# A change to a kernel

A Trainium2 kernel in raw Bass. Each change is traced through the code before it is run; then its result is given, and at the end why.

## The inputs

From the reference program:

~~~python
D_MODEL = 1024
BATCH = 1
SEQ = 512
DEPTH = 1
CONV_W = D_MODEL // 2
N_HEADS = 8
HEAD_DIM = (D_MODEL - CONV_W) // N_HEADS
ATTN_W = N_HEADS * HEAD_DIM
IN_COLS = 3 * CONV_W + 3 * ATTN_W
CONV_K = 3
D_FF = 2816
PLE_DIM = 256
DILATED_PAIRS = ((128, 1), (512, 4), (2048, 16))
BLOCK = 128
EPS = 1e-6
MIX_WIDTH = D_MODEL
A_HEADS = 4
A_DV = MIX_WIDTH // 2 // A_HEADS
A_DK = A_DV // 2
B_HEADS = 4
B_DV = MIX_WIDTH // 2 // B_HEADS
B_DK = B_DV // 2
A_QK = A_HEADS * A_DK
A_V = A_HEADS * A_DV
B_QK = B_HEADS * B_DK
B_V = B_HEADS * B_DV
GLA_RANK = 16
GLA_GATE_TEMP = 16.0
CONV_W_2 = 3
CHUNK = 64
IN_WIDTHS = (2 * A_QK, A_V, A_V, 4 * A_HEADS, B_QK, B_QK, B_V, B_V, 2 * GLA_RANK)
IN_COLS_2 = 2 * A_QK + A_V + A_V + 4 * A_HEADS + B_QK + B_QK + B_V + B_V + 2 * GLA_RANK
_drawn_inputs = setup_inputs
def setup_inputs(seed=0):
    out = dict(first_inputs(seed))
    for name, value in second_inputs(seed + 1).items():
        if name != "x":
            out[name + "_2"] = value
    return out
def setup_inputs(seed=0):
    import zlib
    import numpy as np
    out = dict(_drawn_inputs(seed))
    spreads = {}
    factors = {'conv_b': 7.12,
     'ffn_conv_b': 8.0,
     'g_ple': 6.096,
     'mlstm_conv_b_2': 4.954,
     'mlstm_norm_2': 3.201,
     'gla_b_2': 34.865,
     'ffn_conv_b_2': 6.084,
     'gla_norm_2': 5.644}
    for name, (base, spread) in spreads.items():
        noise = np.random.default_rng([zlib.crc32(name.encode()), seed]).standard_normal(out[name].shape)
        drawn = base * np.exp(spread * noise) if base else spread * noise
        out[name] = __import__('jax').numpy.asarray(drawn.astype(out[name].dtype))
    for name, factor in factors.items():
        out[name] = (out[name] * factor).astype(out[name].dtype)
    return out
~~~

## The kernel

This version passes the check below. Parts that the changes do not touch are left out, as marked.

~~~python
from contextlib import ExitStack
import concourse.bass as bass
from concourse import mybir
F32 = mybir.dt.float32
F32R = mybir.dt.float32r
ALU = mybir.AluOpType
ACT = mybir.ActivationFunctionType
P = 128
T = 512
NT = T // P
D = 1024
DK = D // P
DFF = 2816
FC = DFF // P
CW = 512
CK = CW // P
H1 = 8
HD = 64
H2 = 4
DV = 128
UW = 8 * P
NS = 6
EPS = 1e-6
# ... lines 24 to 37 left out
NPRM = _param_columns()
class Stage:
    def __init__(self, sem, base):
        self.sem = sem
        self.base = base
UNITS = {}
# ... lines 44 to 49 left out
        UNITS[name] = (at, n)
# ... lines 51 to 55 left out
WB = 4
def tokens(j, n=1):
    return slice(j * P, (j + n) * P)
def build(nc, dram, out):
    ctx = ExitStack()
    with ctx:
        base = [(nc.sbuf_base + 63) // 64 * 64]
        def put(name, shape, dt, at=None):
            size = 4
            for s in shape[1:]:
                size *= s
            if at is None:
                at = base[0]
                base[0] += (size + 31) // 32 * 32
            return nc.alloc_sbuf_tensor_at(name, shape, dt, offset=at)
        KB = 1024
        X = put("X", [P, DK, T], F32)
# ... lines 73 to 76 left out
        AH = put("AH", [P, DK, T], F32R)
        AL = put("AL", [P, DK, T], F32R)
        WL_at = base[0]
        RAW = put("RAW", [P, NS, UW], F32)
        WL = put("WL", [P, NS, UW], F32R, WL_at)
        WH = put("WH", [P, NS, UW], F32R)
        TMP_at = base[0]
        TMP = put("TMP", [P, 4, T], F32)
        PAD = put("PAD", [P, 2, T + 2], F32)
        ACC = put("ACC", [P, T], F32)
        SQ = put("SQ", [P, 2, T], F32)
        RS = put("RS", [P, T], F32)
        PRM = put("PRM", [P, NPRM], F32)
        CST = put("CST", [P, 3, P], F32)
        COL = put("COL", [P, 256], F32)
# ... lines 92 to 97 left out
        IDENT, INVD, BONE = (CST[:, i, :] for i in range(3))
        YH = put("YH", [P, DK, T], F32R, S_at)
        YL = put("YL", [P, DK, T], F32R, S_at + 16 * KB)
# ... lines 101 to 108 left out
        RC = COL[:, 252:256]
# ... lines 110 to 120 left out
        YB = put("YB", [P, H2, T], F32, R + 8 * KB)
# ... lines 122 to 133 left out
        YM = put("YM", [P, H2, T], F32, R + 24 * KB)
        ROWS = put("ROWS", [P, 4, T], F32, VA_at)
        WT = put("WT", [P, 2, 2, T], F32, R + 36 * KB)
        MIX = put("MIX", [P, DK, T], F32, S_at + 32 * KB)
        MIX2 = put("MIX2", [P, DK, T], F32, A_at)
        PS = ctx.enter_context(nc.psum_tensor("PS", [P, 8, T], F32))
        CUMP = PS[:, 2:4, :]
        pb = [PS[:, i, :] for i in range(8)]
        def sem(name):
            return ctx.enter_context(nc.semaphore(name))
        def prm(name, i=0, rows=slice(0, P)):
            return PRM[rows, PCOLS[name] + i:PCOLS[name] + i + 1]
# ... lines 146 to 150 left out
        def ge(eng, s, v, more=0):
            if isinstance(s, Stage):
                s, more = s.sem, more + s.base
            eng.wait_ge(s, v + more)
        def wait(eng, s, i, per, v):
# ... lines 156 to 165 left out
        def conv_source(m):
            return pb[CBANK[m]] if m < 2 else TMP[:, m - 2, :]
# ... lines 168 to 172 left out
        MROWS = (PAD[0:8, 1, 0:T], SQ[0:8, 0, :])
        EPS_C, EPS64_C, ONE_C = prm("eps", 0), prm("eps", 1), prm("eps", 2)
        s_raw = [sem(f"s_raw{i}") for i in range(NS)]
        s_hi = sem("s_hi")
        s_split = sem("s_split")
        s_used = sem("s_used")
        s_xin = [sem(f"s_xin{i}") for i in range(4)]
        s_prm = sem("s_prm")
        s_cst = sem("s_cst")
        s_bt = sem("s_bt")
        s_out = sem("s_out")
        s_pad = sem("s_pad")
        s_vc = sem("s_vc")
# ... lines 186 to 197 stand in the diff
        s_cuf, s_cx, s_c0, s_yc, s_ycsq, s_ycacc, s_ycms, s_ycsd, s_yn, s_yl = (
            sem(f"s_{w}") for w in ("cuf", "cx", "c0", "yc", "ycsq", "ycacc", "ycms", "ycsd", "yn", "yl"))
        s_s, s_sc, s_nm, s_e, s_pt, s_ptc, s_pv, s_ya, s_yss, s_yan, s_yt, s_yh = (
            sem(f"s_{w}") for w in ("s", "sc", "nm", "e", "pt", "ptc", "pv", "ya", "yss", "yan", "yt", "yh"))
        s_ynh = sem("s_ynh")
        FS = {"ffn": {}, "ffn2": {}}
        for w in ("pad", "t1", "ta", "t3", "act", "up", "h", "sh", "sl"):
            s_chunk = sem(f"s_ffn_{w}")
            FS["ffn"][w], FS["ffn2"][w] = Stage(s_chunk, 0), Stage(s_chunk, FC)
        s_pin, s_ph, s_pl, s_pgt, s_sg, s_pm, s_ppj, s_pp = (
            sem(f"s_{w}") for w in ("pin", "ph", "pl", "pgt", "sg", "pm", "ppj", "pp"))
# ... lines 209 to 214 left out
        s_num = sem("s_num")
        s_nr, s_stkd, s_ymo = sem("s_nr"), sem("s_stkd"), sem("s_ymo")
        CBANK = (4, 5, 7, 6)
        s_ybr = sem("s_ybr")
        s_y2p = sem("s_y2p")
# ... lines 220 to 226 stand in the diff
            sem(f"s_{w}") for w in ("sel", "row", "rw8", "gabs", "stk", "stt", "cols", "dup", "msk", "gpr", "lax",
                                      "la", "xg", "lm"))
        s_vb, s_aof, s_dd, s_ee, s_lv, s_gs, s_gb, s_sad, s_sao, s_go, s_oc, s_ybq = (
            sem(f"s_{w}") for w in ("vb", "aof", "dd", "ee", "lv", "gs", "gb", "sad", "sao", "go", "oc", "ybq"))
        s_apad, s_a1, s_a3, s_aqk, s_br, s_va, s_zero = (
            sem(f"s_{w}") for w in ("apad", "a1", "a3", "aqk", "br", "va", "zero"))
        s_bc, s_ms2, s_ad, s_w, s_sw, s_mo, s_hb, s_hf, s_hst, s_gn, s_y2t, s_y2h, s_y2l = (
            sem(f"s_{w}") for w in ("bc", "ms2", "ad", "w", "sw", "mo", "hb", "hf", "hst", "gn", "y2t",
# ... lines 235 to 243 left out
        def _(sp):
            def load_x(k):
                sp.dma_start(X[:, k:k + 2, :], dram["x"][:, k:k + 2, :]).then_inc(s_xin[k // 2], 16)
            load_x(0)
            sp.dma_start(PRM[:], dram["params"]).then_inc(s_prm, 16)
            for u in range(NU):
                slot, width = u % NS, width_of(u)
                if u >= NS:
                    sp.wait_ge(s_used, u - NS + 1)
                sp.dma_start(RAW[:, slot, 0:width], dram["w"][u, :, 0:width]).then_inc(s_raw[slot], 16)
                if u < 3:
                    load_x(2 * u + 2)
                if u == 0:
# ... lines 257 to 263 stand in the diff
        @block.gpsimd
        def _(pool):
            def split(u):
                slot, width = u % NS, width_of(u)
                if u >= NS:
                    pool.wait_ge(s_used, u - NS + 1)
                pool.wait_ge(s_raw[slot], 16 * (u // NS + 1))
                nc.gpsimd.tensor_scalar(WH[:, slot, 0:width], RAW[:, slot, 0:width], 1.0, 1.0, ALU.mult, ALU.mult
                                        ).then_inc(s_hi, 1)
                pool.wait_ge(s_hi, u + 1)
                nc.gpsimd.tensor_tensor(WL[:, slot, 0:width], RAW[:, slot, 0:width],
                                        WH[:, slot, 0:width].bitcast(F32), ALU.subtract).then_inc(s_split, 1)
# ... lines 276 to 278 left out
            split_range(0, UNITS["wo"][0] + NS)
# ... lines 280 to 283 left out
            split_range(UNITS["wo"][0] + NS, UNITS["wo2"][0] + 4)
# ... lines 285 to 287 left out
                r = BSS[:, NT * h:NT * h + NT].rearrange("p (i o) -> p i o", o=1).to_broadcast([P, NT, DV])
                nc.gpsimd.tensor_tensor(y, y, r, ALU.mult).then_inc(s_ybr, 1)
            split_range(UNITS["wo2"][0] + 4, UNITS["wo2"][0] + NS)
            for m in range(H2):
                pool.wait_ge(s_y2h, m + 1)
# ... lines 293 to 305 stand in the diff
                nc.tensor.matmul(o, lh, rh, start=start, stop=False)
                nc.tensor.matmul(o, lh, rl, start=False, stop=False)
                return nc.tensor.matmul(o, ll, rh, start=False, stop=stop)
            def ready(u):
                pe.wait_ge(s_split, u + 1)
            def col_tiles(u, slots, tiles, o, hi, lo, each=None, start=True, stop=True):
                s = u % NS
                for n, k in zip(slots, tiles):
                    if each is not None:
                        ge(pe, each, k + 1)
                    c = tokens(n)
                    ins = mm3(o, WH[:, s, c], WL[:, s, c], hi[:, k, :], lo[:, k, :],
                              start and n == slots[0], stop and n == slots[-1])
                return ins
            def col_unit(u, o, hi, lo, each=None):
                return col_tiles(u, range(DK), range(DK), o, hi, lo, each)
            def side_by_side(u0, banks, hi, lo, each, before):
                for n in range(len(banks)):
                    ready(u0 + n)
# ... lines 325 to 337 stand in the diff
                    ge(pe, each, 2 * n + 2)
                for t in range(NT):
                    for kk in range(2):
                        k = 2 * n + kk
                        c = slice(kk * T, (kk + 1) * T)
                        ins = mm3(pb[banks + t], hi[:, k, tokens(t)], lo[:, k, tokens(t)], WH[:, s, c], WL[:, s, c],
                                  k == 0, k == DK - 1)
                return ins
            def statistic(n, with_columns=False, bank=6):
                ge(pe, s_acc[n], DK)
                ins = nc.tensor.matmul(pb[bank], INVD, ACC[:], start=True, stop=True)
                if with_columns:
                    for t in range(NT):
# ... lines 351 to 356 stand in the diff
                pe.wait_ge(s_zsq, u + 1)
                if u >= 2:
                    pe.wait_ge(s_hsd, u - 1)
                nc.tensor.matmul(pb[2 + u % 2], BONE, TMP[:, 2 + u % 2, :], start=True, stop=True
                                 ).then_inc(s_hms, 1)
            for u in range(8):
                ready(u0 + u)
                if u >= 2:
                    pe.wait_ge(s_z, u - 1)
                col_unit(u0 + u, pb[u % 2], AH, AL, s_gl["mix"] if u == 0 else None).then_inc(s_used, 1)
                if u == 0:
                    statistic("mix", True)
                if u >= 1:
                    head_sums(u - 1)
            for n in range(4):
                u = UNITS["v"][0] + n
                ready(u)
                if n == 0:
                    ge(pe, s_sd["mix"], 1)
                    pe.wait_ge(s_rcd, 1)
                row_unit(u, n, AH, AL).then_inc(s_used, 1)
# ... lines 378 to 409 left out
            for n in range(steps + 2):
                if n < steps:
                    score_step(n)
                    for t in range(3 * n, 3 * n + 3):
# ... lines 414 to 421 left out
                        ins = mm3(pb[cu % 2], WH[:, u % NS, tokens(k)], WL[:, u % NS, tokens(k)],
                                  AH[:, k, :], AL[:, k, :], k == 0, k == DK - 1)
# ... lines 424 to 429 left out
            pe.wait_ge(s_ycacc, CK)
            pe.wait_ge(s_cuf, 12)
            nc.tensor.matmul(pb[0], INVD, ACC[:], start=True, stop=True).then_inc(s_ycms, 1)
            def turn_attention():
                pe.wait_ge(s_ptc, steps)
                pe.wait_ge(s_ya, steps)
                for i in range(NT):
                    pe.wait_ge(s_yan, i + 1)
                    for b in range(CK):
                        ins = nc.tensor.transpose(pb[4 + b][:, tokens(i)], YA[:, i, tokens(b)], IDENT)
# ... lines 440 to 446 stand in the diff
                col_unit(UNITS["wo"][0] + m, pb[m % WB], YH, YL).then_inc(s_used, 1)
            def ffn(f, norm, down, free):
                S, u0 = FS[f], UNITS[f][0]
                def chunk(c, each=None):
                    for w, s in enumerate((S["pad"], S["up"])):
                        u = u0 + 2 * c + w
                        ready(u)
                        wait(pe, s, 0, 1, c - FB + 1)
                        col_unit(u, pb[2 * (c % FB) + w], AH, AL, each).then_inc(s_used, 1)
                        if each is not None and w == 0:
# ... lines 457 to 463 stand in the diff
                    chunk(1)
                for c in range(2, FC):
                    chunk(c)
                u0 = UNITS[down][0]
                def down_tile(m):
                    k0 = 0
                    wait(pe, free, 0, 1, m - 1)
                    for q, nt in enumerate(DOWN_TILES):
                        u = u0 + 4 * m + q
                        ready(u)
                        if q == 3 and m == 0:
                            ge(pe, S["sl"], FC)
# ... lines 476 to 479 left out
                ge(pe, S["sl"], FC - 1)
                for m in range(DK):
                    down_tile(m)
            ffn("ffn", "ffn", "down", s_x["ple"])
# ... lines 484 to 496 left out
            for m in range(DK):
# ... lines 498 to 503 left out
                col_unit(u, pb[m % 2], AH, AL, s_gl["ple"] if m == 0 else None).then_inc(s_used, 1)
# ... lines 505 to 513 left out
            def value_unit(name, n, k, each=None):
                u = UNITS[name][0] + n
                ready(u)
                row_unit(u, k, GH, GL, each=each).then_inc(s_used, 1)
# ... lines 518 to 523 left out
            col_unit(u, pb[1], GH, GL, s_gl["mix2"]).then_inc(s_used, 1)
# ... lines 525 to 649 left out
            def lstm_mix(n):
# ... lines 651 to 656 left out
                for d in range(2):
                    pe.wait_ge(s_sw, 2 * n + d + 1)
                    tiles = range(j, NT) if d == 0 else range(0, j + 1)
# ... lines 660 to 677 left out
            def turn_output(n):
# ... lines 679 to 687 left out
                src = YB[:, n, :] if n < H2 else YM[:, n - H2, :]
# ... lines 689 to 704 left out
            u0 = UNITS["wo2"][0]
            order = (4, 5, 6, 7, 0, 1, 2, 3)
            for n in range(WB):
                ready(u0 + n)
            for q, k in enumerate(order):
# ... lines 710 to 715 left out
                for n in range(WB):
                    s = (u0 + n) % NS
                    ins = mm3(pb[n], WH[:, s, tokens(k)], WL[:, s, tokens(k)], YH[:, k, :], YL[:, k, :],
                              q == 0, q == DK - 1)
                    if q == DK - 1:
                        ins.then_inc(s_used, 1)
            for m in range(WB, DK):
# ... lines 723 to 732 stand in the diff
            def link(ins):
                n_ac[0] += 1
                ins.then_inc(s_ac, 1)
                act.wait_ge(s_ac, n_ac[0])
            A = nc.scalar.activation
            def norm_tile(n, gain, i, per, j, hi, x=None, split=True):
                src = at(X, i, j, per) if x is None else x
                if split:
                    wait(act, s_x[n], i, per, j + 1)
# ... lines 742 to 747 stand in the diff
            act.wait_ge(s_prm, 16)
            for k in range(DK):
                if k % 2 == 0:
                    act.wait_ge(s_xin[k // 2], 16)
                A(AH[:, k, :], X[:, k, :], ACT.Copy, scale=prm("g_mix", k)).then_inc(s_gh["mix"].sem, 1)
                if k >= 2:
                    ge(act, s_acc["mix"], k - 1)
                A(SQ[:, k % 2, :], X[:, k, :], ACT.Square).then_inc(s_sq["mix"].sem, 1)
            norm_root("mix")
            A(RC, pb[7][:, 0:NT], ACT.Sqrt, bias=EPS_C).then_inc(s_rcd, 1)
            def head_root(u):
                act.wait_ge(s_hms, u + 1)
                q = u < CK
                A(SC[:, u % 2, :], pb[2 + u % 2], ACT.Sqrt, bias=EPS64_C if q else EPS_C,
                  scale=1.0 if q else 1.0 / HD).then_inc(s_hsd, 1)
            for u in range(8):
# ... lines 764 to 766 left out
                A(TMP[:, 2 + u % 2, :], TMP[:, u % 2, :], ACT.Square).then_inc(s_zsq, 1)
# ... lines 768 to 775 left out
            for t in range(NT):
                A(V[:, t, :], pb[4 + t], ACT.Copy, scale=RC[:, t:t + 1]).then_inc(s_v, 1)
# ... lines 778 to 786 left out
            def conv_square(j):
# ... lines 788 to 792 left out
                A(SQ[:, j % 2, :], YC[:, j, :], ACT.Square).then_inc(s_ycsq, 1)
            def attention_square(i):
                act.wait_ge(s_ya, H1 * (NT - i))
                A(TMP[:, 3, :], YA[:, i, :], ACT.Square, accum_out=YS[:, i:i + 1]).then_inc(s_yss, 1)
                act.wait_ge(s_yss, NT - i)
            steps = NT * H1
            for n in range(steps + 1):
# ... lines 800 to 804 left out
                if n >= 1:
# ... lines 806 to 810 left out
                    A(PT[:, m % 2, 0:w], pb[4 + m % 2][:, 0:w], ACT.Copy).then_inc(s_ptc, 1)
# ... lines 812 to 821 left out
            A(TMP[:, 3, :], pb[0], ACT.Sqrt, bias=EPS_C, scale=float(D) / CW).then_inc(s_ycsd, 1)
            for j in range(CK):
                act.wait_ge(s_yn, j + 1)
                A(YH[:, j, :], SC[:, j % 2, :], ACT.Copy).then_inc(s_ynh, 1)
            act.wait_ge(s_yt, 1)
            act.wait_ge(s_yl, CK)
            for b in range(CK):
                A(YH[:, CK + b, :], pb[4 + b], ACT.Copy, scale=prm("g_oa", b)).then_inc(s_yh, 1)
# ... lines 830 to 833 left out
            def ffn(f, norm, func, down):
                S = FS[f]
                norm_root(norm)
                def chunk(i, j):
                    wait(act, S["pad"], i, 2, j + 1)
                    wait(act, S["h"], i, 2, j - 1)
                    A(TMP[:, j, :], PAD[:, j, 0:T], ACT.Identity, bias=prm_at("fcb" + sfx, 0, i, 2, j),
                      scale=prm_at("fcw" + sfx, 0, i, 2, j)).then_inc(S["t1"].sem, 1)
                    wait(act, S["t3"], i, 2, j + 1)
                    A(TMP[:, j, :], TMP[:, j, :], func).then_inc(S["act"].sem, 1)
                    wait(act, S["h"], i, 2, j + 1)
                    A(at(SH, i, j, 2), TMP[:, 2 + j, :], ACT.Copy).then_inc(S["sh"].sem, 1)
# ... lines 846 to 848 left out
                u0 = UNITS[down][0]
                if f == "ffn":
                    ge(act, S["sl"], FC)
                    act.dma_start(PIN[:], dram["p"]).then_inc(s_pin, 16)
                    act.wait_ge(s_pin, 16)
                    for q in range(2):
                        A(PH[:, q, :], PIN[:, q, :], ACT.Copy).then_inc(s_ph, 1)
                def tile(i, j):
# ... lines 857 to 862 stand in the diff
                          ).then_inc(s_mix2, 1)
                for m in range(DK):
                    tile(m // 2, m % 2)
            ffn("ffn", "ffn", ACT.Silu, "down")
            for m in range(DK):
# ... lines 868 to 871 left out
                A(PP[:, m, :], pb[PBANK[m % 4]], ACT.Copy).then_inc(s_pp, 1)
                if m == 3:
                    norm_root("ple")
                    act.dma_start(SEL[64:96, 0:H2 * P], dram["gla_w"]).then_inc(s_sel, 16)
            for m in range(DK + 2):
                if m < DK:
                    act.wait_ge(s_pgt, m + 1)
                    A(SG[:, m, :], TMP[:, m % 2, :], ACT.Sigmoid).then_inc(s_sg, 1)
                if m >= 2:
                    norm_tile("mix2", "pre2", (m - 2) // 2, 2, m % 2, GH)
            norm_root("mix2", 2)
            A(RC, pb[3][:, 0:NT], ACT.Sqrt, bias=EPS_C).then_inc(s_rcd, 1)
# ... lines 884 to 886 left out
            def gate_abs(g):
                act.wait_ge(s_gm, g + 1)
                A(LOGS[g // 2][:, g % 2, :], pb[2 + g % 2], ACT.Abs, bias=prm("glab", g)).then_inc(s_gr, 1)
            def gate_exp(p):
                act.wait_ge(s_gr, 2 * (p + 1))
                A(LOGS[p], LOGS[p], ACT.Exp, scale=-1.0).then_inc(s_gx, 1)
            def gate_log(p):
                act.wait_ge(s_gx, p + 1)
                A(LOGS[p], LOGS[p], ACT.Ln, bias=ONE_C).then_inc(s_lax, 1)
            rows = slice(0, 8)
            act.wait_ge(s_row, 1)
            A(ROW[0], SQ[rows, 0, :], ACT.Identity, bias=prm("gib", 0, rows)).then_inc(s_gabs, 1)
# ... lines 899 to 905 left out
            A(ROW[2], ROW[2], ACT.Ln, bias=ONE_C[rows]).then_inc(s_rw8, 1)
            def stack_row():
                act.wait_ge(s_gabs, 2)
                A(STK[32:40, :], ROW[1], ACT.Copy).then_inc(s_stk, 1)
            def gate_columns():
                act.wait_ge(s_stt, 1)
                link(A(CG, pb[6].rearrange("p (t g r) -> p t g r", t=NT, g=4)[:, :, :, 0:8], ACT.Copy))
                A(CG[:, :, 2:4, :], CG[:, :, 2:4, :], ACT.Exp, scale=-1.0).then_inc(s_cols, 1)
            def keys_copied(p):
                act.wait_ge(s_dup, 2 * (p + 1))
                A(KQT[:, p, :, :], PS[:, 0:2, :], ACT.Copy).then_inc(s_kqc, 1)
            def sums_copied(p):
                act.wait_ge(s_xg, 2 * (p + 1))
                A(CUMP, XG[:], ACT.Copy).then_inc(s_xgc, 1)
# ... lines 920 to 923 left out
            for t in range(NT):
                A(VB[:, t, :], pb[4 + t], ACT.Copy, scale=RC[:, t:t + 1]).then_inc(s_vb, 1)
            def decay_step(p, l):
# ... lines 927 to 930 left out
                A(d[:, :, :, 1, :], d[:, :, :, 1, :], ACT.Exp, scale=1.0 / 16.0).then_inc(s_ee, 1)
            def conv_first_tap(m):
                dst = (AQ if m < 2 else AK)[:, m % 2, :]
                act.wait_ge(s_apad, m + 1)
                A(dst, conv_source(m), ACT.Identity, bias=prm("mcb", m), scale=prm("mcw", 4 + m)).then_inc(s_a1, 1)
# ... lines 936 to 939 left out
            def heads_out(p):
                act.wait_ge(s_go, NT * (p + 1))
                act.wait_ge(s_lv, NL * (p + 1))
                A(YB[:, 2 * p:2 * p + 2, :], PS[:, 6:8, :], ACT.Copy).then_inc(s_oc, 1)
            def far_copied(n):
# ... lines 945 to 947 left out
                A(SAB[:, n % 2, :, :], PS[:, 2:4, :], ACT.Copy).then_inc(s_sao, 1)
# ... lines 949 to 960 left out
            for t in range(NT):
                A(AO[:, t, :], pb[4 + t], ACT.Sigmoid, scale=RC[:, t:t + 1]).then_inc(s_aof, 1)
# ... lines 963 to 983 left out
            for t in range(NT):
                A(VA[:, t, :, 0:DV], pb[4 + t].rearrange("p (h c) -> p h c", h=H2), ACT.Copy,
                  scale=RC[:, t:t + 1]).then_inc(s_va, 1)
# ... lines 987 to 989 left out
            def high_gated(heads):
                for m in heads:
                    act.wait_ge(s_yg, m + 1)
                    A(YH[:, H2 + m, :], BR[:, m, :], ACT.Copy).then_inc(s_y2h, 1)
            def high_turned(heads):
                for m in heads:
                    act.wait_ge(s_y2t, H2 + m + 1)
                    A(YH[:, m, :], pb[TBANK[H2 + m]], ACT.Copy, scale=prm("mnorm", m)).then_inc(s_y2h, 1)
            def stabilisers_copied(h):
# ... lines 999 to 1004 left out
                for d in range(2):
                    A(STAB[h % 2][:, d, :], pb[d], ACT.Copy).then_inc(s_bcc, 1)
# ... lines 1007 to 1014 left out
            for n in range(NT * H2 + 1):
                if n < NT * H2:
# ... lines 1017 to 1019 left out
                    for d in range(2):
# ... lines 1021 to 1025 left out
                        A(WT[:, n % 2, d, tokens(j)], WT[:, n % 2, d, tokens(j)], ACT.Exp).then_inc(s_w, 1)
                    if j == 2 and h < H2 - 1:
                        stabilisers_copied(h + 1)
                if n and n % NT == 0:
# ... lines 1030 to 1033 left out
                    for b, c in ((0, 3), (1, 3), (2, 2)):
                        ins = A(NUM[:, 3 * b:3 * b + c, :].rearrange("p q c -> p (q c)"),
                                PS[:, 4 + b, 0:c * (DV + 1)], ACT.Copy)
# ... lines 1037 to 1039 left out
                if n == 6:
                    act.wait_ge(s_ybq, 1)
                    A(BSS, BSS, ACT.Sqrt, bias=EPS_C, scale=1.0 / DV).then_inc(s_gn, 1)
# ... lines 1043 to 1047 left out
            scaled_states(H2 - 1)
            act.wait_ge(s_ybq, 2)
            A(MSS, MSS, ACT.Sqrt, bias=EPS_C, scale=1.0 / DV).then_inc(s_gn, 1)
            high_turned(range(0, H2))
            for m in range(DK):
# ... lines 1053 to 1062 stand in the diff
            n_vc = [0]
            def link(ins):
                n_vc[0] += 1
                ins.then_inc(s_vc, 1)
                dve.wait_ge(s_vc, n_vc[0])
            def low(n, gain, i, per, j, hi, lo):
                wait(dve, s_gh[n], i, per, j + 1)
                V_.scalar_tensor_tensor(at(lo, i, j, per), at(X, i, j, per), prm_at(gain, 0, i, per, j),
                                        at(hi, i, j, per).bitcast(F32), ALU.mult, ALU.subtract
                                        ).then_inc(s_gl[n].sem, 1)
            def add_square(n, i, per, j):
                wait(dve, s_sq[n], i, per, j + 1)
                if i == 0 and j == 0:
                    V_.tensor_copy(ACC[:], SQ[:, 0, :]).then_inc(s_acc[n].sem, 1)
# ... lines 1077 to 1082 stand in the diff
                ge(dve, s_rs[n], 1)
                if columns:
                    dve.wait_ge(s_rcd, columns)
                    V_.reciprocal(RC, RC).then_inc(s_rc, 1)
            link(V_.memset(PAD[:], 0.0))
            dve.wait_ge(s_prm, 16)
            for k in range(DK):
                low("mix", "g_mix", k // 2, 2, k % 2, AH, AL)
                add_square("mix", k // 2, 2, k % 2)
            norm_reciprocal("mix", 1)
            gq = UNITS["qk"][0]
            def normed(u):
                dve.wait_ge(s_hsd, u + 1)
                r = SC[:, u % 2, :]
                link(V_.reciprocal(r, r))
                V_.scalar_tensor_tensor((QT if u < CK else KT)[:, u % CK, :], TMP[:, u % 2, :],
                                        prm("qg" if u < CK else "kg"), r, ALU.mult, ALU.mult).then_inc(s_qk, 1)
            for u in range(8):
# ... lines 1101 to 1105 left out
                V_.tensor_tensor(TMP[:, u % 2, :], pb[u % 2], RS[:], ALU.mult).then_inc(s_z, 1)
# ... lines 1107 to 1109 left out
            def conv_c(j):
                dve.wait_ge(s_used, uc + 3 * j + 1)
                V_.tensor_tensor(TMP[:, 0, :], pb[(3 * j) % 2], RS[:], ALU.mult).then_inc(s_cuf, 1)
            def conv_x(j):
                dve.wait_ge(s_used, uc + 3 * j + 2)
                V_.tensor_tensor(TMP[:, 1, :], pb[(3 * j + 1) % 2], RS[:], ALU.mult).then_inc(s_cuf, 1)
                dve.wait_ge(s_cuf, 3 * j + 2)
                V_.tensor_tensor(PAD[:, 0, 2:T + 2], TMP[:, 0, :], TMP[:, 1, :], ALU.mult).then_inc(s_cx, 1)
            def conv_b(j):
# ... lines 1119 to 1125 left out
                V_.tensor_tensor(YC[:, j, :], t, RS[:], ALU.mult).then_inc(s_yc, 1)
            def conv_sum(j):
                dve.wait_ge(s_ycsq, j + 1)
                if j == 0:
                    V_.tensor_copy(ACC[:], SQ[:, 0, :]).then_inc(s_ycacc, 1)
                else:
                    dve.wait_ge(s_ycacc, j)
                    V_.tensor_tensor(ACC[:], ACC[:], SQ[:, j % 2, :], ALU.add).then_inc(s_ycacc, 1)
# ... lines 1134 to 1142 left out
            for n in range(steps + 3):
                if n < steps:
# ... lines 1145 to 1149 left out
                    V_.tensor_tensor_reduce(SC[:, n % 2, 0:w], pb[2 + n % 2][:, 0:w], BT[:, h, T - w:T], 1.0, -3e38,
                                            ALU.add, ALU.max, MX[:, n:n + 1]).then_inc(s_sc, 1)
# ... lines 1152 to 1167 left out
            V_.reciprocal(YS, YS).then_inc(s_ysr, 1)
            dve.wait_ge(s_ycsd, 1)
            link(V_.reciprocal(TMP[:, 3, :], TMP[:, 3, :]))
            for j in range(CK):
                if j >= 2:
                    dve.wait_ge(s_yl, j - 1)
# ... lines 1174 to 1177 left out
                V_.tensor_tensor(YL[:, j, :], SC[:, j % 2, :], YH[:, j, :].bitcast(F32), ALU.subtract
                                 ).then_inc(s_yl, 1)
            for b in range(CK):
                dve.wait_ge(s_yh, b + 1)
                V_.scalar_tensor_tensor(YL[:, CK + b, :], pb[4 + b], prm("g_oa", b),
                                        YH[:, CK + b, :].bitcast(F32), ALU.mult, ALU.subtract).then_inc(s_yl, 1)
            for m in range(DK):
                dve.wait_ge(s_used, UNITS["wo"][0] + m + 1)
                V_.tensor_tensor(X[:, m, :], X[:, m, :], pb[m % WB], ALU.add).then_inc(s_x["ffn"].sem, 1)
# ... lines 1187 to 1191 left out
            def ffn(f, norm, down):
                S, u0 = FS[f], UNITS[f][0]
                sfx, o = ("", 2) if f == "ffn" else ("2", 1)
                norm_reciprocal(norm)
                def up(i, j):
                    wait(dve, s_used, i, 4, u0 + 2 * j + 2)
                    wait(dve, S["sl"], i, 2, j - 1)
                    V_.tensor_tensor(TMP[:, 2 + j, :], pb[2 * ((2 * i + j) % FB) + 1], RS[:], ALU.mult).then_inc(S["up"].sem, 1)
                def chunk(i, j):
                    wait(dve, s_used, i, 4, u0 + 2 * j + 1)
                    wait(dve, S["t3"], i, 2, j - 1)
                    V_.tensor_tensor(PAD[:, j, o:o + T], pb[2 * ((2 * i + j) % FB)], RS[:], ALU.mult).then_inc(S["pad"].sem, 1)
# ... lines 1204 to 1208 left out
                    V_.scalar_tensor_tensor(t, PAD[:, j, 1:T + 1], prm_at("fcw" + sfx, FC, i, 2, j), t,
                                            ALU.mult, ALU.add).then_inc(S["ta"].sem, 1)
                    wait(dve, S["ta"], i, 2, j + 1)
                    V_.scalar_tensor_tensor(t, PAD[:, j, 2:T + 2], prm_at("fcw" + sfx, 2 * FC, i, 2, j), t,
                                            ALU.mult, ALU.add).then_inc(S["t3"].sem, 1)
# ... lines 1214 to 1217 left out
                    V_.tensor_tensor(TMP[:, 2 + j, :], TMP[:, j, :], TMP[:, 2 + j, :], ALU.mult
                                     ).then_inc(S["h"].sem, 1)
                    wait(dve, S["sh"], i, 2, j + 1)
                    V_.tensor_tensor(at(SL, i, j, 2), TMP[:, 2 + j, :], at(SH, i, j, 2).bitcast(F32),
# ... lines 1222 to 1224 left out
                u0 = UNITS[down][0]
# ... lines 1226 to 1229 left out
                                         ).then_inc(s_pl, 1)
                def tile(i, j):
                    if f == "ffn":
                        wait(dve, s_used, i, 8, u0 + 4 * (j + 1))
                        V_.tensor_tensor(at(X, i, j, 2), at(X, i, j, 2), pb[4 + j], ALU.add
# ... lines 1235 to 1241 stand in the diff
            ffn("ffn", "ffn", "down")
            norm_reciprocal("ple")
            def g4(m):
                low("mix2", "pre2", m // 2, 2, m % 2, GH, GL)
                add_square("mix2", m // 2, 2, m % 2)
            dve.wait_ge(s_pp, DK)
            for m in range(DK + 2):
                if m < DK:
# ... lines 1250 to 1252 left out
                    V_.tensor_tensor(TMP[:, m % 2, :], pb[m % 2], RS[:], ALU.mult).then_inc(s_pgt, 1)
                if 1 <= m <= DK:
# ... lines 1255 to 1258 left out
                    V_.tensor_tensor(X[:, n, :], X[:, n, :], SG[:, n, :], ALU.add).then_inc(s_x["mix2"].sem, 1)
# ... lines 1260 to 1265 left out
            V_.tensor_tensor(SQ[:, 0, :], pb[1], RS[:], ALU.mult).then_inc(s_row, 1)
# ... lines 1267 to 1278 left out
            def gate_maxima():
# ... lines 1280 to 1285 left out
                V_.tensor_tensor(STK[96:104, :], BRV, MB, ALU.add).then_inc(s_stkd, 1)
            def key_projected(name, n):
                dve.wait_ge(s_used, UNITS[name][0] + n + 1)
                V_.tensor_tensor(pb[0], pb[0], RS[:], ALU.mult).then_inc(s_dup, 1)
            def query_projected(name, n):
                dve.wait_ge(s_used, UNITS[name][0] + n + 1)
                V_.scalar_tensor_tensor(pb[1], pb[1], 0.125, RS[:], ALU.mult, ALU.mult).then_inc(s_dup, 1)
            def cumulated(g):
# ... lines 1294 to 1299 left out
                if d == 0:
                    V_.tensor_tensor_scan(c, low, log, 0.0, ALU.add, ALU.subtract).then_inc(s_xg, 1)
                else:
                    V_.memset(c[:, 0:1], 0.0)
                    V_.tensor_tensor_scan(c[:, 1:T], low[:, 0:T - 1], log[:, 0:T - 1], 0.0,
                                          ALU.add, ALU.subtract).then_inc(s_xg, 1)
# ... lines 1306 to 1338 left out
            def conv_scaled(m):
                dve.wait_ge(s_used, unit_of(m) + 1)
                V_.tensor_tensor(conv_source(m), pb[CBANK[m]], RS[:], ALU.mult).then_inc(s_apad, 1)
            def conv_tapped(m):
# ... lines 1343 to 1347 left out
                V_.scalar_tensor_tensor(dst[:, 0:T - 1], x[:, 1:T], prm("mcw", 8 + m), dst[:, 0:T - 1],
                                        ALU.mult, ALU.add).then_inc(s_a3, 1)
            masked = TMP[:, 0:2, 0:7 * HD]
            def near_summed(n):
# ... lines 1352 to 1358 left out
                V_.tensor_reduce(near_sums(n), masked.rearrange("p h (m c) -> p h c m", c=HD),
                                 mybir.AxisListType.X, ALU.add).then_inc(s_nr, 1)
                dve.wait_ge(s_nr, n + 1)
            def gate_read(m):
                dve.wait_ge(s_used, UNITS["br"][0] + m + 1)
                V_.tensor_tensor(BR[:, m, :], pb[4 + m if m < 2 else 7], RS[:], ALU.mult).then_inc(s_brr, 1)
# ... lines 1365 to 1411 left out
            def exponents(n):
# ... lines 1413 to 1417 left out
                for d in range(2):
                    c = CG[:, j, d, h + H2 * d:h + H2 * d + 1]
                    V_.scalar_tensor_tensor(WT[:, n % 2, d, tokens(j)], STAB[h % 2][:, d, tokens(j)], c, NEG[:, d, :],
                                            ALU.add, ALU.add).then_inc(s_ad, 1)
# ... lines 1422 to 1430 left out
            def state_out(h):
# ... lines 1432 to 1438 left out
                V_.reciprocal(DN, DN).then_inc(s_hb, 1)
            def state_sum(h):
# ... lines 1441 to 1450 left out
                V_.tensor_tensor(y, y, AO[:, :, tokens(h)], ALU.mult).then_inc(s_ymo, 1)
# ... lines 1452 to 1457 left out
            def low_turned(heads):
                for m in heads:
                    dve.wait_ge(s_y2h, H2 + m + 1)
                    V_.scalar_tensor_tensor(YL[:, m, :], pb[TBANK[H2 + m]], prm("mnorm", m),
                                            YH[:, m, :].bitcast(F32), ALU.mult, ALU.subtract).then_inc(s_y2l, 1)
            for n in range(NT * H2 + 1):
# ... lines 1464 to 1473 left out
                if 1 <= n <= H2:
                    if n == 1:
                        dve.wait_ge(s_oc, 2)
                    ins = head_squares(YB, n - 1, BSS, TMP[:, 1, :])
                    if n < H2:
                        link(ins)
                    else:
                        ins.then_inc(s_ybq, 1)
                if n == 7:
                    dve.wait_ge(s_gn, 1)
                    V_.reciprocal(BSS, BSS).then_inc(s_bsr, 1)
# ... lines 1485 to 1488 left out
            dve.wait_ge(s_gn, 2)
            link(V_.reciprocal(MSS, MSS))
            gated(0)
            for h in range(H2):
# ... lines 1493 to 1504 stand in the diff
                    add_square("ffn2", (m - 1) // 2, 2, (m - 1) % 2)
# ... lines 1506 to 1519 stand in the diff
    consts[:, 0] = np.eye(P)
    consts[:, 1] = 1.0 / D
    consts[:, 2] = r[:, None] // HD == r[None] // HD
    dist = r[:, None] - np.arange(T)[None] + (T - P)
# ... lines 1524 to 1526 left out
    bias = (log[:, None] - slopes[None, :, None] * np.maximum(dist, 0)[:, None]).astype(np.float32)
    masks = np.zeros((P, 7, HD), np.float32)
    s, t = r[:, None] % HD, np.arange(HD)[None]
    for m, b in enumerate(SMALL[1:]):
        masks[:, m] = (s // (2 * b) == t // (2 * b)) & (s // b != t // b)
    masks[:, 6] = 2.0 * (s == t)
    sel = np.zeros((P, 8, P), np.float32)
    for i in range(8):
        sel[i, i] = -1.0
    neg = np.zeros((P, 2, P), np.float32)
    neg[:, 0] = np.where(r[:, None] <= r[None], 0.0, -1e30)
    neg[:, 1] = np.where(r[:, None] >= r[None], 0.0, -1e30)
    return consts, bias, masks.reshape(P, 7 * HD), sel.reshape(P, 8 * P), neg
# ... lines 1540 to 1553 left out
def _layout(np, a):
# ... lines 1555 to 1568 left out
    w = np.concatenate([
# ... lines 1570 to 1573 left out
        gate_up(g("ffn_w_gate_2"), g("ffn_w_up_2")), _down_units(np, g("ffn_w_down_2"))], axis=0)
    gw = np.zeros((32, 2, 2, P), w2.dtype)
    for d in range(2):
        gw[16 * d:16 * d + 16, :, d] = g("gla_w2_2")[d].reshape(16, 2, P)
    prm = np.zeros((P, NPRM), np.float32)
    def put(name, v, rows=slice(0, P)):
# ... lines 1580 to 1586 stand in the diff
                      ("fcb", "ffn_conv_b"), ("fcb2", "ffn_conv_b_2"), ("mnorm", "mlstm_norm_2"),
                      ("gnorm", "gla_norm_2")):
        put(name, cols(g(src).reshape(-1)))
    for name, src in (("cw", "conv_w"), ("mcw", "mlstm_conv_w_2"), ("fcw", "ffn_conv_w"), ("fcw2", "ffn_conv_w_2")):
        put(name, taps(g(src)))
# ... lines 1592 to 1597 left out
    return w, gw.reshape(32, H2 * P), prm
def kernel(**inputs):
# ... lines 1600 to 1603 left out
    w, gw, prm = _layout(np, a)
    consts, bias, masks, sel, neg = _masks(np)
    tiles = lambda v: np.ascontiguousarray(v.T.reshape(-1, P, T).transpose(1, 0, 2))
# ... lines 1607 to 1616 left out
~~~

## The check

Each version is built for the chip and then run in the instruction-level simulator with its race detector on. The run must end, and the outputs must be finite and agree with the reference within bounds. A version can fail by a data race, a semaphore race, a deadlock, NaN or inf, wrong values, a read of memory that it has not written, or a refusal by the build. The simulator fills memory that was never written with NaN and refuses most reads of bytes that still belong to an earlier tile. The race detector takes semaphore waits and drains, with what follows from them, as order. Queue order serves between TensorE's matmuls and transposes, except in the row-tile case below; on another engine it does not order a compute instruction's write after an earlier compute instruction's read, whatever the distance. It also counts as data races, when nothing orders them, two engines on one PSUM bank and 32-partition quadrant, reads included; two matmuls from different row tiles of one tiling mode into one bank and quadrant; and two Pool instructions in which different Q7 cores both read or both write the same 16 partitions, the cores being counted from each operand's start partition. A wait on an engine's compute instruction covers its earlier compute instructions. Most reads of SBUF or PSUM bytes last written under another tensor's name are refused, padding included.

## Change 1, to the kernel above

~~~diff
--- before.py
+++ after.py
@@ -186,12 +186,16 @@
         s_ac = sem("s_ac")
         ALL = ("mix", "ffn", "ple", "mix2", "post", "ffn2", "fpost")
         SPLIT = tuple(n for n in ALL if n not in ("post", "fpost"))
-        def stages(w, names, per):
-            s = sem(f"s_{w}")
-            return {n: Stage(s, per * i) for i, n in enumerate(names)}
+        LAST = ("post", "fpost")
+        def stages(w, names, per, fewer=()):
+            s, counts = sem(f"s_{w}"), [per - (n in fewer) for n in names]
+            return {n: Stage(s, sum(counts[:i])) for i, n in enumerate(names)}
         s_x = stages("x", ("ffn", "ple", "mix2", "ffn2", "fpost"), DK)
         s_gh, s_gl = stages("gh", SPLIT, DK), stages("gl", SPLIT, DK)
-        s_sq, s_acc = stages("sq", ALL, DK), stages("acc", ALL, DK)
+        s_sq, s_acc = stages("sq", ALL, DK), stages("acc", ALL, DK, LAST)
+        s_diag, s_bcast = stages("diag", LAST, 2), stages("bcast", LAST, 1)
+        s_adiag, s_xpool, s_half = stages("adiag", LAST, 2), sem("s_xpool"), sem("s_half")
+        RCOL, DIAG, RSP = COL[:, 248:252], RS.rearrange("p (t c) -> p t c", t=NT), pb[7]
         s_ms, s_sd, s_rs = stages("ms", ALL, 1), stages("sd", ALL, 1), stages("rs", ALL, 1)
         s_z, s_zsq, s_hms, s_hsd, s_qk = (sem(f"s_{w}") for w in ("z", "zsq", "hms", "hsd", "qk"))
         s_v, s_rc, s_rcd = sem("s_v"), sem("s_rc"), sem("s_rcd")
@@ -220,7 +224,7 @@
         STAB = (TMP[:, 2:4, :], STB)
         TBANK = (7, 7, 7, 7, 4, 5, 6, 7)
         s_mn = sem("s_mn")
-        OWN = 3
+        OWN = 4
         PBANK = (2, 3, 7, 1)
         s_mix, s_mix2, s_bcc = sem("s_mix"), sem("s_mix2"), sem("s_bcc")
         (s_sel, s_row, s_rw8, s_gabs, s_stk, s_stt, s_cols, s_dup, s_msk, s_gpr, s_lax, s_la, s_xg, s_lm) = (
@@ -257,7 +261,7 @@
                     sp.dma_start(CST[:], dram["consts"]).then_inc(s_cst, 16)
                 if u == 3:
                     sp.dma_start(BT[:], dram["bias"]).then_inc(s_bt, 16)
-            for k in range(DK):
+            for k in range(OWN):
                 ge(sp, s_x["fpost"], k + 1)
                 sp.dma_start(out[:, k, :], X[:, k, :]).then_inc(s_out, 16)
             sp.wait_ge(s_out, 16 * DK)
@@ -293,13 +297,10 @@
                 nc.gpsimd.tensor_tensor(YL[:, H2 + m, :], BR[:, m, :], YH[:, H2 + m, :].bitcast(F32),
                                         ALU.subtract).then_inc(s_y2p, 1)
             split_range(UNITS["wo2"][0] + NS, UNITS["ffn2"][0] + NS)
-            def over_rms(n, mix, done, tiles):
-                ge(pool, s_rs[n], 1)
-                pool.wait_ge(done, DK)
-                for m in tiles:
-                    nc.gpsimd.tensor_tensor(mix[:, m, :], mix[:, m, :], RS[:], ALU.mult).then_inc(s_mn, 1)
             split_range(UNITS["ffn2"][0] + NS, NU)
-            over_rms("fpost", MIX2, s_mix2, range(OWN, DK))
+            for m in range(OWN, DK):
+                pool.wait_ge(s_mn, m - OWN + 1)
+                nc.gpsimd.tensor_tensor(X[:, m, :], X[:, m, :], MIX2[:, m, :], ALU.add).then_inc(s_xpool, 1)
         @block.tensor
         def _(pe):
             def mm3(o, lh, ll, rh, rl, start, stop):
@@ -325,13 +326,18 @@
                 for k in range(DK):
                     if k in before:
                         before[k]()
-                    ge(pe, each, k + 1)
-                    for n, b in enumerate(banks):
-                        s = (u0 + n) % NS
-                        ins = mm3(pb[b], WH[:, s, tokens(k)], WL[:, s, tokens(k)], hi[:, k, :], lo[:, k, :],
-                                  k == 0, k == DK - 1)
-                        if k == DK - 1:
-                            ins.then_inc(s_used, 1)
+                    for part, stage in enumerate(each):
+                        ge(pe, stage, k + 1)
+                        for n, b in enumerate(banks):
+                            s = (u0 + n) % NS
+                            if part == 0:
+                                nc.tensor.matmul(pb[b], WH[:, s, tokens(k)], hi[:, k, :], start=(k == 0), stop=False)
+                                nc.tensor.matmul(pb[b], WL[:, s, tokens(k)], hi[:, k, :], start=False, stop=False)
+                            else:
+                                ins = nc.tensor.matmul(pb[b], WH[:, s, tokens(k)], lo[:, k, :], start=False,
+                                                       stop=(k == DK - 1))
+                                if k == DK - 1:
+                                    ins.then_inc(s_used, 1)
             def row_unit(u, n, hi, lo, banks=4, each=None):
                 s = u % NS
                 if each is not None:
@@ -351,6 +357,24 @@
                         ins = nc.tensor.matmul(pb[bank + 1][:, t:t + 1], ACC[:, tokens(t)], INVD[:, 0:1],
                                                start=True, stop=True)
                 ins.then_inc(s_ms[n].sem, 1)
+            def root_columns(n):
+                ge(pe, s_acc[n], DK - 1)
+                for part, src in enumerate((ACC, SQ[:, 1, :])):
+                    if part:
+                        ge(pe, s_sq[n], DK)
+                    for t in range(NT):
+                        ins = nc.tensor.matmul(pb[6][:, t:t + 1], src[:, tokens(t)], INVD[:, 0:1],
+                                               start=(part == 0 and t == 0), stop=(part == 1 and t == NT - 1),
+                                               skip_group_check=True)
+                ins.then_inc(s_ms[n].sem, 1)
+            def root_broadcast(n):
+                for t in range(NT):
+                    if t < 2:
+                        ge(pe, s_diag[n], t + 1)
+                    else:
+                        ge(pe, s_adiag[n], t - 1)
+                    ins = nc.tensor.matmul(RSP[:, tokens(t)], INVD, DIAG[:, t, :], start=True, stop=True)
+                ins.then_inc(s_bcast[n].sem, 1)
             pe.wait_ge(s_cst, 16)
             u0 = UNITS["qk"][0]
             def head_sums(u):
@@ -440,7 +464,7 @@
                 ins.then_inc(s_yt, 1)
             pe.wait_ge(s_ycsd, 1)
             pe.wait_ge(s_sc, steps)
-            side_by_side(UNITS["wo"][0], range(WB), YH, YL, s_yl, {CK: turn_attention})
+            side_by_side(UNITS["wo"][0], range(WB), YH, YL, (s_yl, s_yl), {CK: turn_attention})
             for m in range(WB, DK):
                 ready(UNITS["wo"][0] + m)
                 ge(pe, s_x["ffn"], m - WB + 1)
@@ -457,7 +481,7 @@
                             statistic(norm)
                 if f == "ffn2":
                     pe.wait_ge(s_mix, DK)
-                    side_by_side(u0, range(4), AH, AL, s_gl[norm], {DK - 1: lambda: statistic(norm)})
+                    side_by_side(u0, range(4), AH, AL, (s_gh[norm], s_gl[norm]), {DK - 1: lambda: statistic(norm)})
                 else:
                     ge(pe, s_x["ffn"], DK - 2)
                     chunk(0, s_gl[norm])
@@ -723,10 +747,11 @@
                 ready(u0 + m)
                 pe.wait_ge(s_mix, m - WB + 1)
                 col_unit(u0 + m, pb[m % WB], YH, YL).then_inc(s_used, 1)
-            statistic("post")
-            ge(pe, s_sd["post"], 1)
+            root_columns("post")
+            root_broadcast("post")
             ffn("ffn2", "ffn2", "down2", s_mix2)
-            statistic("fpost")
+            root_columns("fpost")
+            root_broadcast("fpost")
         @block.scalar
         def _(act):
             n_ac = [0]
@@ -742,6 +767,12 @@
                     A(at(hi, i, j, per), src, ACT.Copy, scale=prm_at(gain, 0, i, per, j)).then_inc(s_gh[n].sem, 1)
                 wait(act, s_acc[n], i, per, j - 1)
                 A(SQ[:, j % 2, :], src, ACT.Square).then_inc(s_sq[n].sem, 1)
+            def root_of_columns(n):
+                ge(act, s_ms[n], 1)
+                A(RCOL, pb[6][:, 0:NT], ACT.Sqrt, bias=prm("eps", 3), scale=2.0 ** -20).then_inc(s_sd[n].sem, 1)
+                ge(act, s_rs[n], 1)
+                for t in range(2, NT):
+                    A(DIAG[:, t, :], IDENT, ACT.Copy, scale=RCOL[:, t:t + 1]).then_inc(s_adiag[n].sem, 1)
             def norm_root(n, bank=6):
                 ge(act, s_ms[n], 1)
                 A(RS[:], pb[bank], ACT.Sqrt, bias=EPS_C).then_inc(s_sd[n].sem, 1)
@@ -857,6 +888,8 @@
                     if f == "ffn":
                         norm_tile("ple", "g_ple", i, 2, j, AH)
                     else:
+                        if i == 0 and j == 0:
+                            A(COL[:, 247:248], EPS_C, ACT.Sqrt).then_inc(s_half, 1)
                         wait(act, s_used, i, 8, u0 + 4 * (j + 1))
                         norm_tile("fpost", None, i, 2, j, None, x=pb[4 + j], split=False)
                         A(at(MIX2, i, j, 2), pb[4 + j], ACT.Copy, scale=prm_at("fpost2", 0, i, 2, j)
@@ -1053,10 +1086,13 @@
                 act.wait_ge(s_used, UNITS["wo2"][0] + m + 1)
                 norm_tile("post", None, m // 2, 2, m % 2, None, x=pb[m % WB], split=False)
                 A(MIX[:, m, :], pb[m % WB], ACT.Copy, scale=prm("post2", m)).then_inc(s_mix, 1)
-            norm_root("post")
+            root_of_columns("post")
             x_tiles("ffn2", "fpre2", AH)
             ffn("ffn2", "ffn2", ACT.Gelu_apprx_tanh, "down2")
-            norm_root("fpost")
+            root_of_columns("fpost")
+            for m in range(OWN, DK):
+                act.wait_ge(s_xpool, m - OWN + 1)
+                act.dma_start(out[:, m, :], X[:, m, :]).then_inc(s_out, 16)
         @block.vector
         def _(dve):
             V_ = nc.vector
@@ -1077,6 +1113,13 @@
                 else:
                     wait(dve, s_acc[n], i, per, j)
                     V_.tensor_tensor(ACC[:], ACC[:], SQ[:, j % 2, :], ALU.add).then_inc(s_acc[n].sem, 1)
+            def column_reciprocal(n):
+                ge(dve, s_sd[n], 1)
+                V_.reciprocal(RCOL, RCOL).then_inc(s_rs[n].sem, 1)
+                ge(dve, s_rs[n], 1)
+                for t in range(2):
+                    V_.tensor_scalar(DIAG[:, t, :], IDENT, RCOL[:, t:t + 1], None, ALU.mult
+                                     ).then_inc(s_diag[n].sem, 1)
             def norm_reciprocal(n, columns=0):
                 ge(dve, s_sd[n], 1)
                 V_.reciprocal(RS[:], RS[:]).then_inc(s_rs[n].sem, 1)
@@ -1235,7 +1278,7 @@
                                          ).then_inc(s_x["ple"].sem, 1)
                         low("ple", "g_ple", i, 2, j, AH, AL)
                         add_square("ple", i, 2, j)
-                    else:
+                    elif i < 3 or j == 0:
                         add_square("fpost", i, 2, j)
                 for m in range(DK):
                     tile(m // 2, m % 2)
@@ -1493,12 +1536,13 @@
                 if h + 1 < H2:
                     gated(h + 1)
                 low_turned(range(h, h + 1))
-            for m in range(DK):
+            for m in range(DK - 1):
                 add_square("post", m // 2, 2, m % 2)
-            norm_reciprocal("post")
+            column_reciprocal("post")
+            ge(dve, s_bcast["post"], 1)
             for m in range(DK):
                 dve.wait_ge(s_mix, m + 1)
-                link(V_.tensor_tensor(MIX[:, m, :], MIX[:, m, :], RS[:], ALU.mult))
+                link(V_.tensor_tensor(MIX[:, m, :], MIX[:, m, :], RSP, ALU.mult))
                 V_.tensor_tensor(X[:, m, :], X[:, m, :], MIX[:, m, :], ALU.add).then_inc(s_x["ffn2"].sem, 1)
                 if m:
                     low("ffn2", "fpre2", (m - 1) // 2, 2, (m - 1) % 2, AH, AL)
@@ -1506,14 +1550,13 @@
             add_square("ffn2", 3, 2, 1)
             low("ffn2", "fpre2", 3, 2, 1, AH, AL)
             ffn("ffn2", "ffn2", "down2")
-            norm_reciprocal("fpost")
+            column_reciprocal("fpost")
+            ge(dve, s_bcast["fpost"], 1)
             dve.wait_ge(s_mix2, DK)
-            for m in range(DK):
-                if m < OWN:
-                    link(V_.tensor_tensor(MIX2[:, m, :], MIX2[:, m, :], RS[:], ALU.mult))
-                else:
-                    dve.wait_ge(s_mn, m - OWN + 1)
-                V_.tensor_tensor(X[:, m, :], X[:, m, :], MIX2[:, m, :], ALU.add).then_inc(s_x["fpost"].sem, 1)
+            for m in range(OWN):
+                V_.tensor_tensor(MIX2[:, OWN + m, :], MIX2[:, OWN + m, :], RSP, ALU.mult).then_inc(s_mn, 1)
+                link(V_.tensor_tensor(pb[m], MIX2[:, m, :], RSP, ALU.mult))
+                V_.tensor_tensor(X[:, m, :], X[:, m, :], pb[m], ALU.add).then_inc(s_x["fpost"].sem, 1)
 def _masks(np):
     r = np.arange(P)
     consts = np.zeros((P, 3, P), np.float32)
@@ -1580,7 +1623,7 @@
         prm[rows, PCOLS[name]:PCOLS[name] + v.shape[1]] = v
     cols = lambda v: v.reshape(-1, P).T
     taps = lambda v: np.concatenate([cols(x) for x in v], axis=1)
-    put("eps", np.repeat(np.array([[EPS, HD * EPS, 1.0, 0.0]], np.float32), P, axis=0))
+    put("eps", np.repeat(np.array([[EPS, HD * EPS, 1.0, EPS * 2.0 ** -20]], np.float32), P, axis=0))
     for name, src in (("g_mix", "g_mix"), ("g_ffn", "g_ffn"), ("g_ple", "g_ple"), ("pre2", "norm_mix_pre_2"),
                       ("post2", "norm_mix_post_2"), ("fpre2", "norm_ffn_pre_2"), ("fpost2", "norm_ffn_post_2"),
                       ("g_oc", "g_out_conv"), ("g_oa", "g_out_attn"), ("cb", "conv_b"), ("mcb", "mlstm_conv_b_2"),
~~~

### Trace

1. Diff inventory.
 - Semaphores: `stages` gains `fewer`. `s_acc` gives "post" and "fpost" 7 counts. New: `s_diag`, `s_bcast`, `s_adiag`, `s_xpool`, `s_half`, and the views RCOL (COL 248:252), DIAG (RS) and RSP (bank 7).
 - `OWN` goes 3 to 4. SP stores tiles 0-3.
 - Pool: `over_rms` goes; it adds MIX2 into X for tiles 4-7.
 - PE: `side_by_side` takes a pair of stages and splits hi from lo. `root_columns` (bank 6) and `root_broadcast` (bank 7) replace two `statistic` calls; the wait on `s_sd["post"]` goes.
 - ACT: `root_of_columns`, a dummy Sqrt into COL 247, stores of tiles 4-7.
 - DVE: `column_reciprocal`, seven squares per final norm, RSP in place of RS, scratch in banks 0-3.
 - Params: eps column 3 becomes `EPS * 2.0 ** -20`.

2. Do the stage bases agree with the increments? `s_acc` counts are 8,8,8,8,7,8,7, so post starts at 32, ffn2 at 39, fpost at 47. DVE runs `for m in range(DK - 1)` for post: 7. For fpost, `elif i < 3 or j == 0` skips only i=3, j=1: 7. `s_sq` stays at 8 each. `s_diag` gets 2 per norm from `range(2)`, `s_adiag` 2 from `range(2, NT)`, `s_bcast` 1. All match.

3. Is SQ safe with one fewer add? ACT tile 7 of post waits for acc 32+6, the add of tile 5, the former owner of slot 1. Tile 7's square stays in slot 1, and PE waits `ge(pe, s_sq[n], DK)` before reading it. ffn2 tile 0 asks for no acc count before writing slot 0, though tile 6's add is number 39. But `norm_tile` with `split` waits for `s_x["ffn2"]`, which DVE raises after its `s_bcast` wait, after the tile 6 add and after PE's reads. The body of `x_tiles` is left out; its `fpre2`, AH arguments fit that path. ACC is next written by DVE past the same wait.

4. Accumulation in `root_columns`. Output t is [128, 1] in bank 6. Only t=0 of part 0 has `start`. The Trainium skill's PSUM page says such a start clears bits over the whole bank and the quadrants written, so columns 1-3 then overwrite on their first write, and part 1 adds in all four. No second start intervenes. Column t becomes the mean square over all eight tiles. Sound; the `skip_group_check` argument addresses the interleaved groups.

5. Arithmetic. RCOL = sqrt((ms + EPS)·2^-20) = sqrt(ms+EPS)/1024. The reciprocal is 1024/rms. DIAG[t] is IDENT scaled per partition, and INVD holds 1/1024 everywhere, so `matmul(RSP[:, tokens(t)], INVD, DIAG[:, t, :])` gives 1/rms for token c on every partition. Correct. Each of the four has its own start in bank 7; clearing bits leaves data, and nothing accumulates across them.

6. Post chain by hand. DVE reaches acc 39; PE raises `s_ms`; ACT roots RCOL, raises `s_sd`; DVE inverts, raises `s_rs`, waits on it, writes DIAG 0,1; ACT waits for `s_rs`, writes DIAG 2,3; PE waits diag 1, 2 and adiag 1, 2; DVE proceeds on `s_bcast`. No cycle. Was the removed `s_sd["post"]` wait needed before ffn2's statistic overwrites bank 6? `s_diag` follows DVE's wait on `s_sd`, so ACT's read of bank 6 is already behind PE.

7. RS as DIAG: earlier RS readers are DVE instructions, finished before the `s_rs` increment both writers wait for. Afterwards `norm_root("ffn2")` writes RS only after `s_ms["ffn2"]`, later in PE's order than the broadcast. Bytes are written under the name RS. RCOL's second write by ACT waits for fpost's `s_ms`, well after both engines' reads. Other uses of COL 247:252 would be in left-out lines.

8. Banks. Bank 7 was last read by `high_turned` and `low_turned` (TBANK 7): DVE's read precedes its post adds, and ACT's precedes its squares. PE writes bank 7 after both. During post DVE reads bank 7 while PE fills banks 0-3 and then bank 6: disjoint. PE enters banks 0-3 after `pe.wait_ge(s_mix, DK)`, which covers ACT's reads there. Later chunk banks depend on `FB`, left out, but chunk 2 comes after all eight `s_gl`, hence after DVE's last RSP read.

9. `side_by_side`. At k=0, banks 0-3 take WH·hi with start, then WL·hi; then WH·lo adds. At k=7 the last lo has `stop` and raises `s_used` per bank, four in all. hi reads of AH wait for `s_gh[ffn2]` k+1, raised by ACT's copy itself; lo reads wait for `s_gl`. For "wo" both entries are `s_yl`, as strict as before. Could `statistic` before k=7 stall? It needs acc 8, which DVE reaches by `add_square("ffn2",3,2,1)` without k=7. The chain moves.

10. fpost tail on DVE. m=0: MIX2[4] *= RSP (one PSUM input), raises `s_mn` to 1; bank 0 = MIX2[0]·RSP, linked; X[0] += bank 0. m=3: MIX2[7], bank 3, X[3]. No instruction has two PSUM inputs, and PSUM writes are fp32. Are banks 0-3 idle? The gate and up products there were consumed before down2's first tile was complete; ACT reads banks 4, 5 then 6; PE ended with bank 7. DVE's own older reads are covered by its `s_rs` wait.

11. Pool waits `s_mn` 1..4, then adds MIX2[4..7] to X[4..7], SBUF only. DVE never touches those X tiles after that, and ACT's MIX2 writes lie behind DVE's `s_mix2` wait. Old `s_mn` producers went with `over_rms`, so DVE is the sole incrementer printed.

12. Stores. SP sends tiles 0-3 on `s_x["fpost"]` 1..4; ACT sends 4-7 on `s_xpool` 1..4. `s_out` gets 128 in all, and its only wait is for 128, so no partial count can satisfy it.

13. Small items. IDENT is now read by ACT and DVE; PE waited `s_cst` long before, and both wait on PE. The dummy Sqrt writes COL 247 once, reads EPS_C, and nobody waits on `s_half`. `RS.rearrange` on a tensor and `tensor_scalar` with None for the second scalar look regular. Five semaphores are added; the total cannot be formed.

14. Weighing. No fault emerged in order, counts or values. The riskiest access is PE's read of SQ slot 1 against ffn2's rewrite, closed by `ge(dve, s_bcast["post"], 1)` ahead of `s_x["ffn2"]`. What remains is unseen use of COL 247-251. The forecast is a pass.

Verdict before the run: it passes the check (chance of passing: 86 in 100).

### Result

The version passed the check. It also gave the right result on a Trainium2 chip.

## Why change 1 passed

A near version failed with a data race:

~~~text
PsumBankConflict: PSUM bank conflict (core 0): DVE READ(PS) and the earlier Activation READ(PS) both use PSUM bank 7, partitions 0-31, and nothing orders them: the earlier instruction is Activation instruction #596 and engine DVE is only synchronized with Activation instructions through #595.
Prior Instruction I-9425 : ACT Activation wait:S[s_bcast]>=2 out=[dt.float32@TMP_57_set:[[2048, 128], [1, 512]]] in=[dt.float32@PS_set+3584:[[4096, 128], [1, 512]], 0, 1, 0] func=ActivationFunctionType.Copy  update:S[s_rcopy]++1
[cut]
~~~

From that version to this one (the hunks that bear on the fault; 3 others are left out):

~~~diff
--- before.py
+++ after.py
@@ -299,11 +299,7 @@
             split_range(UNITS["wo2"][0] + NS, UNITS["ffn2"][0] + NS)
             split_range(UNITS["ffn2"][0] + NS, NU)
-            pool.wait_ge(s_rcopy, 1)
-            pool.wait_ge(s_mix2, DK)
             for m in range(OWN, DK):
-                nc.gpsimd.tensor_tensor(MIX2[:, m, :], MIX2[:, m, :], TMP[:, 0, :], ALU.mult).then_inc(s_mn, 1)
-                if m > OWN:
-                    pool.wait_ge(s_mn, m - OWN + 1)
-                    nc.gpsimd.tensor_tensor(X[:, m, :], X[:, m, :], MIX2[:, m, :], ALU.add).then_inc(s_xpool, 1)
+                pool.wait_ge(s_mn, m - OWN + 1)
+                nc.gpsimd.tensor_tensor(X[:, m, :], X[:, m, :], MIX2[:, m, :], ALU.add).then_inc(s_xpool, 1)
         @block.tensor
         def _(pe):
@@ -1095,8 +1091,6 @@
             ffn("ffn2", "ffn2", ACT.Gelu_apprx_tanh, "down2")
             root_of_columns("fpost")
-            ge(act, s_bcast["fpost"], 1)
-            A(TMP[:, 0, :], RSP, ACT.Copy).then_inc(s_rcopy, 1)
-            for m in range(OWN + 1, DK):
-                act.wait_ge(s_xpool, m - OWN)
+            for m in range(OWN, DK):
+                act.wait_ge(s_xpool, m - OWN + 1)
                 act.dma_start(out[:, m, :], X[:, m, :]).then_inc(s_out, 16)
         @block.vector
@@ -1560,11 +1554,8 @@
             ge(dve, s_bcast["fpost"], 1)
             dve.wait_ge(s_mix2, DK)
-            for m in range(OWN + 1):
-                if m < OWN:
-                    link(V_.tensor_tensor(pb[m], MIX2[:, m, :], RSP, ALU.mult))
-                else:
-                    dve.wait_ge(s_mn, 1)
-                V_.tensor_tensor(X[:, m, :], X[:, m, :], pb[m] if m < OWN else MIX2[:, m, :], ALU.add
-                                 ).then_inc(s_x["fpost"].sem, 1)
+            for m in range(OWN):
+                V_.tensor_tensor(MIX2[:, OWN + m, :], MIX2[:, OWN + m, :], RSP, ALU.mult).then_inc(s_mn, 1)
+                link(V_.tensor_tensor(pb[m], MIX2[:, m, :], RSP, ALU.mult))
+                V_.tensor_tensor(X[:, m, :], X[:, m, :], pb[m], ALU.add).then_inc(s_x["fpost"].sem, 1)
 def _masks(np):
     r = np.arange(P)
~~~

The riskiest place is bank 7 in the last norm, where `RSP` holds the broadcast reciprocal. In this version only DVE reads it after PE's broadcast: `ge(dve, s_bcast["fpost"], 1)` orders PE's write before those reads. ACT's last PSUM read there is bank 6, in `root_of_columns`; after that it only copies `IDENT` into `DIAG` in SBUF and issues stores. Pool cannot read PSUM, so DVE scales Pool's tiles through `MIX2[:, OWN + m, :]` in SBUF and raises `s_mn`.

The near version fed Pool by an ACT copy, `A(TMP[:, 0, :], RSP, ACT.Copy)`. That is the named ACT instruction: it waits `S[s_bcast]>=2`, updates `s_rcopy` and reads `PS_set+3584`, which is 7·512. The DVE read is likely the first `link(V_.tensor_tensor(pb[m], MIX2[:, m, :], RSP, ALU.mult))`. Both waited for the same broadcast, and DVE's `s_mix2` wait covers only ACT work before the copy; only Pool waited on `s_rcopy`.

The message states the rule: two engines on one bank and partitions, reads included, need order. The Trainium skill's PSUM page agrees, listing ScalarE read with VectorE read as a measured collision. Removing the copy and `s_rcopy` removes the pair. The near version on a chip: not run.

The trace in hindsight. Steps 8 and 10 decided it, the first keeping DVE's bank 7 reads apart from PE's banks, the second placing ACT on "banks 4, 5 then 6". Step 14 ranked the SQ slot 1 read as riskiest and did not single out ACT and DVE sharing bank 7, the place where the near version broke. The recounts hold: acc bases 32, 39 and 47, seven adds in each final norm, `s_out` at 128, five new semaphores. Step 3 leaned on the left-out body of `x_tiles`, step 8 on the left-out `FB`; step 7 left other uses of COL 247:252 open, and step 13 the semaphore total. The pass settles those doubts for this build and the checker; the chip result was also right.

To carry over. When a broadcast result is left in a PSUM bank and used from there, list every engine that reads the bank after the producer's semaphore: two readers released by the same wait still need an order between them, even though both only read.
